# Two-layer trunk: gated recurrence, MLPs, attention, residual additions and layer norms

A Trainium2 kernel in raw Bass, and a series of changes to it. Each change is traced through the code, then its result is given.

The sync engine streams weight blocks into the eight slots of `wst`. The scalar engine copies each block to `wh`, the vector engine writes the remainder to `wl`, each with four slots, and the tensor engine multiplies both parts into PSUM. The semaphores `stage_full`, `wh_done`, `wl_done` and `mm_done` pace that pipeline by block number, and `psum_free` hands the banks back. Between the splits the scalar, vector and GpSimd engines do the convolution, recurrence, gating, attention and normalisation. The norm gains and biases that the vector engine applies to `res` pass through one pair of buffers, `gain_row` and `bias_row`, which `load_rows` fills for each of four norms; the refills wait for `prepped`, and `rows_loaded` counts the fills.

## The inputs

The reference program's inputs, by name, type and shape:

~~~text
x: float32 [1, 256, 2048]
ln_g: float32 [2, 2, 2048]
ln_b: float32 [2, 2, 2048]
mlp_w1: float32 [2, 2048, 8192]
mlp_w2: float32 [2, 8192, 2048]
rg_w_in: float32 [1, 2048, 4096]
rg_conv_w: float32 [1, 4, 2048]
rg_conv_b: float32 [1, 2048]
rg_gate_a_w: float32 [1, 8, 256, 256]
rg_gate_a_b: float32 [1, 8, 256]
rg_gate_x_w: float32 [1, 8, 256, 256]
rg_gate_x_b: float32 [1, 8, 256]
rg_lambda: float32 [1, 2048]
rg_w_out: float32 [1, 2048, 2048]
moba_w_qkv: float32 [1, 2048, 6144]
moba_w_out: float32 [1, 2048, 2048]
rwkv_mu: float32 [0, 6, 2048]
rwkv_w_rkv: float32 [0, 3, 2048, 2048]
rwkv_w0: float32 [0, 2048]
rwkv_w_w1: float32 [0, 2048, 96]
rwkv_w_w2: float32 [0, 96, 2048]
rwkv_a0: float32 [0, 2048]
rwkv_a_w1: float32 [0, 2048, 96]
rwkv_a_w2: float32 [0, 96, 2048]
rwkv_g_w1: float32 [0, 2048, 256]
rwkv_g_w2: float32 [0, 256, 2048]
rwkv_k_k: float32 [0, 2048]
rwkv_k_a: float32 [0, 2048]
rwkv_r_k: float32 [0, 32, 64]
rwkv_lnx_g: float32 [0, 2048]
rwkv_lnx_b: float32 [0, 2048]
rwkv_w_out: float32 [0, 2048, 2048]
pool_w: float32 [0, 4, 512, 512]
pool_scale: float32 [0, 2048]
~~~

## The kernel

This version passes the check below. Parts that the changes do not touch are left out, as marked.

~~~python
from contextlib import ExitStack
import numpy as np
import concourse.bass as bass
from concourse import mybir
F32 = mybir.dt.float32
F32R = mybir.dt.float32r
ALU = mybir.AluOpType
ACT = mybir.ActivationFunctionType
AX_X = mybir.AxisListType.X
P = 128
T = 256
D = 2048
NC = D // P
HALVES = T // P
GROUP = 4
NG = NC // GROUP
COLS = GROUP * P
KCH = 2
BLOCKS = NC // KCH
BLK = KCH * COLS
SPLITS = 4
AHEAD = 4
D_FF = 8192
SLABS = D_FF // D
LRU_BLOCKS = 8
LRU_W = D // LRU_BLOCKS
CONV = 4
LRU_C = 8.0
ROPE_HALF = 16
DEPTH = 2
ALPHA = (2.0 * DEPTH) ** 0.25
LN_EPS = 1e-5
QK_SCALE = 128 ** -0.5
NEG = -1e30
B_U = 0
B_GATES = B_U + NG * BLOCKS
B_G = B_GATES + BLOCKS
B_RO = B_G + NG * BLOCKS
B_MLP0 = B_RO + NG * BLOCKS
B_QKV = B_MLP0 + 2 * SLABS * NG * BLOCKS
B_MO = B_QKV + 3 * NG * BLOCKS
B_MLP1 = B_MO + NG * BLOCKS
B_END = B_MLP1 + 2 * SLABS * NG * BLOCKS
SLAB_BLOCKS = 2 * NG * BLOCKS
T_U, T_G, T_RO, T_MLP0, T_MO, T_MLP1 = 0, 4, 8, 12, 44, 48
R_X, R_CONV, R_RO, R_LN0, R_SQ0, R_LN1, R_ATT, R_LN2, R_SQ1 = 0, 8, 16, 24, 32, 64, 72, 80, 88
AHEAD_X = 2
LATE = AHEAD + BLOCKS - 1
START = AHEAD + 2
NEXT = LATE + 3
STEPS = NC // 2
HELD = BLOCKS - SPLITS
Z_DVE = 2 + NG
C_LNG, C_LNB, C_CONVW, C_CONVB, C_BA, C_BX, C_LAM = 0, 64, 128, 192, 208, 224, 240
def build_trunk(nc, x, ln_g, ln_b, mlp_w1, mlp_w2, rg_w_in, rg_conv_w, rg_conv_b, rg_gate_a_w,
                rg_gate_a_b, rg_gate_x_w, rg_gate_x_b, rg_lambda, rg_w_out, moba_w_qkv, moba_w_out,
                rope, out):
    with ExitStack() as ctx:
        def sb(name, shape, dt=F32):
            return ctx.enter_context(nc.sbuf_tensor(name, shape, dt))
        def sem(name):
            return ctx.enter_context(nc.semaphore(name))
# ... lines 63 to 84 left out
        ps = ctx.enter_context(nc.psum_tensor("ps", [P, 8, 512], F32))
# ... lines 86 to 166 left out
        def banks(half):
            return ps[:, 4 * half:4 * half + 4, :]
        def xt_bank(k):
            return ps[:, 4 + k % 4, :].rearrange("p (c t) -> p c t", t=T)
        def cols_of(w, first):
            return w.rearrange("(b k p) n -> b p k n", k=KCH, p=P)[:, :, :, bass.ds(first, COLS)]
        block = ctx.enter_context(nc.Block())
        @block.sync
        def _(sp):
            def load_block(src, kb, b):
                if b is not None:
                    sp.wait_ge(wl_done, b - (BLOCKS - 1))
                sp.dma_start(wst[:, kb, :].rearrange("p (k n) -> p k n", k=KCH), src)\
                  .then_inc(stage_full[kb], 16)
            def load_turn(w, col, b):
                col = sp.snap(col)
                src = cols_of(w, col)
                for kb in range(BLOCKS):
                    load_block(src[kb], kb, b + kb)
            w_in = rg_w_in[0]
            first = cols_of(w_in, D)
            x_src = x[0].rearrange("(a p) n -> p a n", p=P)
            for kb in range(BLOCKS):
                pair = slice(kb * KCH * P, (kb + 1) * KCH * P)
                sp.dma_start(res[:, :, pair], x_src[:, :, pair]).then_inc(x_loaded[kb], 16)
                load_block(first[kb], kb, None)
            for dst, src in ((f2[0:64, 0:P], ln_g.rearrange("a b (c p) -> (a b c) p", p=P)),
                             (f2[64:128, 0:P], ln_b.rearrange("a b (c p) -> (a b c) p", p=P)),
                             (f2[0:64, P:2 * P], rg_conv_w.rearrange("l k (c p) -> (l k c) p", p=P)),
                             (f2[64:80, P:2 * P], rg_conv_b.rearrange("l (c p) -> (l c) p", p=P)),
                             (f2[80:96, P:2 * P], rg_gate_a_b.rearrange("l n (c p) -> (l n c) p", p=P)),
                             (f2[96:112, P:2 * P], rg_gate_x_b.rearrange("l n (c p) -> (l n c) p", p=P)),
                             (f2[112:128, P:2 * P], rg_lambda.rearrange("l (c p) -> (l c) p", p=P)),
                             (ropet[:, :, :], rope)):
                sp.dma_start(dst, src).then_inc(prm_loaded, 16)
            with sp.Fori(1, NG) as t:
                load_turn(w_in, D + t * COLS, B_U + t * BLOCKS)
            for gb in range(BLOCKS):
                w = (rg_gate_a_w, rg_gate_x_w)[(gb // 2) % 2]
                n0 = (gb // 4) * 4 + (gb % 2) * 2
                sp.wait_ge(wl_done, B_GATES + gb - (BLOCKS - 1))
                sp.dma_start(wst[:, gb, :].rearrange("p (k n) -> p k n", n=LRU_W),
                             w[0, n0:n0 + 2].rearrange("n (k p) v -> p (n k) v", p=P))\
                  .then_inc(stage_full[gb], 16)
            with sp.Fori(0, NG) as t:
                load_turn(w_in, t * COLS, B_G + t * BLOCKS)
            load_turn(rg_w_out[0], 0, B_RO)
            sp.wait_ge(h_ready, NG)
            for g in range(NG):
                cols = slice(g * COLS, (g + 1) * COLS)
                sp.dma_start(res[:, :, cols], x_src[:, :, cols]).then_inc(x_again[g], 16)
            with sp.Fori(1, NG) as t:
                load_turn(rg_w_out[0], t * COLS, B_RO + t * BLOCKS)
            def load_rows(n):
                if n == 0:
                    sp.wait_ge(pair_ready, R_RO + BLOCKS)
                else:
                    sp.wait_ge(prepped, NG * (n + 1))
                for dst, src in ((gain_row, ln_g), (bias_row, ln_b)):
                    sp.dma_start(dst, src[n // 2, n % 2:n % 2 + 1, :].to_broadcast([P, D]))\
                      .then_inc(rows_loaded, 16)
            def load_mlp(layer, b0):
                with sp.Fori(0, SLABS) as s:
                    with sp.Fori(0, NG) as t:
                        load_turn(mlp_w1[layer], s * D + t * COLS,
                                  b0 + s * SLAB_BLOCKS + t * BLOCKS)
                    w2 = mlp_w2[layer].rearrange("(s r) n -> s r n", r=D)
                    with sp.Fori(0, NG) as t:
                        b = b0 + NG * BLOCKS + s * SLAB_BLOCKS + t * BLOCKS
                        slab = sp.snap(s + 0)
                        col = sp.snap(t * COLS)
                        for kb in range(BLOCKS):
                            src = w2[bass.ds(slab, 1), kb * KCH * P:(kb + 1) * KCH * P,
                                     bass.ds(col, COLS)]
                            load_block(src.rearrange("s (k p) n -> p (s k) n", p=P), kb, b + kb)
            load_rows(0)
            load_mlp(0, B_MLP0)
            with sp.Fori(0, NG) as g:
                for part in range(3):
                    load_turn(moba_w_qkv[0], part * D + g * COLS,
                              B_QKV + (3 * g + part) * BLOCKS)
            load_rows(1)
            with sp.Fori(0, NG) as t:
                load_turn(moba_w_out[0], t * COLS, B_MO + t * BLOCKS)
            load_rows(2)
            load_mlp(1, B_MLP1)
            load_rows(3)
            for h in range(HALVES):
                for g in range(NG):
                    sp.wait_ge(out_done, h * NG + g + 1)
                    cols = slice(g * COLS, (g + 1) * COLS)
                    sp.dma_start(out[0, h * P:(h + 1) * P, cols], res[:, h, cols]).then_inc(stored, 16)
            sp.wait_ge(stored, 16 * HALVES * NG)
        @block.gpsimd
        def _(pool):
            pool.memset(ident[:, :], 0.0).then_inc(consts, 1)
            pool.memset(ones[:, :], 1.0 / D).then_inc(consts, 1)
            pool.memset(maskt[:, :], 0.0).then_inc(consts, 1)
            pool.wait_ge(consts, 3)
            pool.affine_select(out=ident[:, :], in_=ident[:, :], compare_op=ALU.not_equal, fill=1.0,
                               base=0, pattern=[[-1, P]], channel_multiplier=1).then_inc(consts, 1)
            for lo, base, n in ((0, 0, P), (P, P, 2 * P)):
                pool.affine_select(out=maskt[:, lo:lo + n], in_=maskt[:, lo:lo + n],
                                   compare_op=ALU.is_ge, fill=NEG, base=base,
                                   pattern=[[-1, n]], channel_multiplier=1).then_inc(consts, 1)
            pool.wait_ge(sig_done, 4)
            for g in range(NG):
                rows = slice(g * GROUP, (g + 1) * GROUP)
                if g >= 1:
                    pool.wait_ge(ui_ready, g)
                pool.tensor_tensor(e1[:, :, :], hid[:, rows, 0, :], hid[:, rows, 1, :], ALU.add)\
                    .then_inc(ui_sum, 1)
                pool.wait_ge(ui_sum, g + 1)
                pool.tensor_tensor(i3[:, rows, :], i3[:, rows, :], e1[:, :, :], ALU.mult)\
                    .then_inc(ui_ready, 1)
            for g in range(NG):
                rows = slice(g * GROUP, (g + 1) * GROUP)
                pool.wait_ge(rec_link, g + 1)
                pool.wait_ge(ui_ready, g + 1)
                pool.tensor_tensor(i3[:, rows, :], i3[:, rows, :], r3[:, rows, :], ALU.mult)\
                    .then_inc(b_ready, 1)
        @block.tensor
        def _(pe):
# ... lines 290 to 304 left out
            def token_step(half, a, c, part, low):
                s = c // KCH % SPLITS
                w = slice(c % KCH * COLS, (c % KCH + 1) * COLS)
                return pe.matmul(banks(half)[:, a, :], hid[:, c, part, a * P:(a + 1) * P],
                                 (wl if low else wh)[:, s, w], start=(c == 0 and part + low == 0),
                                 stop=(c == NC - 1 and low == 1))
            def token_turn(half, b, ready):
                for kb in range(BLOCKS):
                    pe.wait_ge(pair_ready, ready + (kb + 1))
                    pe.wait_ge(wl_done, b + kb + 1)
                    for c in range(kb * KCH, (kb + 1) * KCH):
                        for part, low in ((0, 0), (1, 0), (0, 1)):
                            for a in range(HALVES):
                                mm = token_step(half, a, c, part, low)
                    mm.then_inc(mm_done, 1)
# ... lines 320 to 340 left out
            def pair(src, b, ready, free):
                for j in range(2):
                    pe.wait_ge(psum_free, free + (j - 1))
                    turn(src, j, b + j * BLOCKS, ready)
            def input_pair(k):
                pe.wait_ge(x_loaded[k], 16)
                if k >= 4:
                    pe.wait_ge(pair_ready, R_X + k - 3)
                for q in range(KCH):
                    for h in range(HALVES):
                        c = k * KCH + q
                        mm = pe.transpose(xt_bank(k)[:, q, h * P:(h + 1) * P],
                                          f1[:, h * D + c * P:h * D + (c + 1) * P], ident[:, :])
                mm.then_inc(xt_done, 1)
            def parameters():
                pe.wait_ge(prm_loaded, 16 * 8)
                pe.wait_ge(pair_ready, R_X + 5)
                for k in range(2):
                    mm = pe.transpose(ps[:, 4, k * P:(k + 1) * P], f2[:, k * P:(k + 1) * P], ident[:, :])
                mm.then_inc(prm_t, 1)
            def keep_warm(times, warm_bank=3):
                for _ in range(times):
                    pe.matmul(ps[:, warm_bank, 0:P], ones[:, :], ones[:, :], start=True, stop=True)
# ... lines 364 to 404 left out
            def token_pair(b, ready, free):
                for j in range(2):
                    pe.wait_ge(psum_free, free + (j - 1))
                    token_turn(j, b + j * BLOCKS, ready)
# ... lines 409 to 435 left out
            def out_unit(b, ready, free, n):
                token_pair(b, ready, free)
                last_pair(b + 2 * BLOCKS, ready, free + 2, n)
            def rest_of_norm(n):
                return {kb: lambda kb=kb: norm_pair(n, kb + 3) for kb in range(1, STEPS - 3)}
            def mlp(b0, ready_x, ready_h, free, n):
                pe.wait_ge(psum_free, free - 1)
                turn(xin, 0, b0, ready_x, rest_of_norm(n - 1))
# ... lines 444 to 446 left out
                def w2(s):
                    with pe.Fori(0, NG // 2) as h:
                        token_pair(b0 + NG * BLOCKS + s * SLAB_BLOCKS + h * (2 * BLOCKS),
                                   ready_h + s * (2 * NG), free + NG + s * (2 * NG) + h * 2)
                def w1(s):
                    with pe.Fori(0, NG // 2) as h:
                        pair(xin, b0 + s * SLAB_BLOCKS + h * (2 * BLOCKS), ready_x, free + s * (2 * NG) + h * 2)
# ... lines 454 to 465 left out
            for it in range(NG // 2):
                for j in range(2):
                    g = it * 2 + j
                    X, Y = banks(j), banks(1 - j)
# ... lines 470 to 512 left out
        def _(act):
            def split_hi(b, turn_no, off):
                kb = off % BLOCKS
                act.wait_ge(stage_full[kb], turn_no * 16 + 16 * (off // BLOCKS + 1))
                if not (isinstance(b, int) and b + off < SPLITS):
                    act.wait_ge(mm_done, b + (off - (SPLITS - 1)))
                act.activation(wh[:, off % SPLITS, :], wst[:, kb, :], ACT.Copy).then_inc(wh_done, 1)
            def splits(b, turn_no, lo=AHEAD, hi=AHEAD + BLOCKS):
                for off in range(lo, hi):
                    split_hi(b, turn_no, off)
            def take_hl(half, b, dst, done):
                act.wait_ge(mm_done, b + BLOCKS)
                act.activation(dst, banks(half)[:, :, T:2 * T], ACT.Copy).then_inc(done, 1)
# ... lines 526 to 531 left out
            def conv_hi_part(g):
                act.wait_ge(conv_link, (g + 1) * (CONV - 1))
                act.activation(hid[:, g * GROUP:(g + 1) * GROUP, 0, :], e1[:, :, :], ACT.Copy)\
                   .then_inc(conv_hi, 1)
            def conv_start(g):
                act.wait_ge(psum_free, T_U + g + 1)
                if g >= 1:
                    act.wait_ge(pair_ready, R_CONV + 2 * g)
                for c in range(g * GROUP, (g + 1) * GROUP):
                    tap = C_CONVW + (CONV - 1) * NC + c
                    ins = act.activation(e1[:, c % GROUP, :], u3[:, c, :], ACT.Identity,
                                         scale=prm[:, tap:tap + 1], bias=prm[:, C_CONVB + c:C_CONVB + c + 1])
                ins.then_inc(conv_begun, 1)
            for t in range(NG):
                b = B_U + t * BLOCKS
# ... lines 547 to 554 left out
                splits(b, t, AHEAD + CONV, LATE)
                take_hl(t % 2, b, u3[:, t * GROUP:(t + 1) * GROUP, :], hl_copied)
                splits(b, t, LATE)
            conv_start(NG - 1)
            for gt in range(4):
                splits(B_GATES, B_GATES // BLOCKS, AHEAD + 2 * gt, AHEAD + 2 * gt + 1)
                act.wait_ge(mm_done, B_GATES + 2 * gt + 2)
                dst, bias = ((r3, C_BA), (i3, C_BX))[gt % 2]
                for o in range(8):
                    c = (gt // 2) * 8 + o
                    sg = act.activation(dst[:, c, :], banks(gt % 2)[:, o // 2, (o % 2) * T:(o % 2 + 1) * T],
                                        ACT.Sigmoid, bias=prm[:, bias + c:bias + c + 1])
                sg.then_inc(sig_done, 1)
                if gt == 0:
                    conv_hi_part(NG - 1)
                splits(B_GATES, B_GATES // BLOCKS, AHEAD + 2 * gt + 1, AHEAD + 2 * gt + 2)
            act.wait_ge(sp_ready, 1)
            act.wait_ge(sig_done, 4)
            def decay(g):
                for c in range(g * GROUP, (g + 1) * GROUP):
                    act.activation(u3[:, c, :], r3[:, c, :], ACT.Exp, scale=small[:, 6, c:c + 1])
                for c in range(g * GROUP, (g + 1) * GROUP):
                    th = act.activation(r3[:, c, :], r3[:, c, :], ACT.Tanh, scale=small[:, 7, c:c + 1])
                th.then_inc(tanh_done, 1)
            def root(g):
                act.wait_ge(tanh_done, g + 1)
                act.activation(r3[:, g * GROUP:(g + 1) * GROUP, :], r3[:, g * GROUP:(g + 1) * GROUP, :],
                               ACT.Sqrt).then_inc(rec_root, 1)
            def gelu(g):
                act.wait_ge(psum_free, T_G + g + 1)
                act.activation(acc[:, g * GROUP:(g + 1) * GROUP, :], acc[:, g * GROUP:(g + 1) * GROUP, :],
                               ACT.Gelu_apprx_tanh).then_inc(gelu_done, 1)
            def product_hi(g):
                act.wait_ge(prod_done, g + 1)
                act.activation(hid[:, g * GROUP:(g + 1) * GROUP, 0, :], acc[:, g * GROUP:(g + 1) * GROUP, :],
                               ACT.Copy).then_inc(prod_hi, 1)
            work = (((2, decay, 0), (2, decay, 1)), ((2, decay, 2), (2, decay, 3)),
                    ((1, root, 0), (0, root, 1), (1, root, 2), (1, root, 3), (2, gelu, 0), (0, gelu, 1)),
                    ((0, product_hi, 0), (2, product_hi, 1), (2, gelu, 2), (0, product_hi, 2)))
            for t in range(NG):
                b, no = B_G + t * BLOCKS, B_G // BLOCKS + t
                off = AHEAD
                for n, what, g in work[t]:
                    splits(b, no, off, off + n)
                    off += n
                    what(g)
                splits(b, no, off, LATE)
                take_hl(t % 2, b, acc[:, t * GROUP:(t + 1) * GROUP, :], hl_copied)
                splits(b, no, LATE)
            gelu(NG - 1)
            product_hi(NG - 1)
            splits(b, no, LATE + 1, NEXT)
            def last_pair(b, no, n):
                splits(b, no, START, NEXT)
                b, no = b + BLOCKS, no + 1
                splits(b, no, START, BLOCKS)
                act.wait_ge(ln_var, 2 * n + 1)
                act.activation(std[:, 0:1], mv[:, 0, 1:2], ACT.Sqrt, bias=eps[:, 0:1]).then_inc(ln_root, 1)
                if n < 3:
                    splits(b, no, BLOCKS, BLOCKS + 1)
                    act.wait_ge(ln_inv, 2 * n + 1)
                    act.wait_ge(ln_shift, n + 1)
                    for g in (2, 3):
                        cols = slice(g * COLS, (g + 1) * COLS)
                        act.activation(res[:, 0, cols], res[:, 0, cols], ACT.Identity, scale=rstd[:, 0:1],
                                       bias=shift[:, 0:1]).then_inc(z_act, 1)
                        if g == 2:
                            splits(b, no, BLOCKS + 1, BLOCKS + 2)
                act.wait_ge(ln_var, 2 * n + 2)
                act.activation(std[:, 1:2], mv[:, 1, 1:2], ACT.Sqrt, bias=eps[:, 0:1]).then_inc(ln_root, 1)
                if n == 3:
                    return
                for k in range(STEPS):
                    act.wait_ge(xt_done, STEPS * (n + 1) + k + 1)
                    for q in range(KCH):
                        c = n * NC + k * KCH + q
                        ins = act.activation(norm_t[:, k * KCH + q, :], xt_bank(k)[:, q, :], ACT.Identity,
                                             scale=prm[:, C_LNG + c:C_LNG + c + 1],
                                             bias=prm[:, C_LNB + c:C_LNB + c + 1])
                    ins.then_inc(v_done, 1)
                    if k in (1, 2, 3, 4):
                        off = BLOCKS + 1 + k
                        splits(b, no, off, off + 1)
            def out_unit(b0, n):
                act.activation(tok[:, 1, 0:1], eps[:, 0:1], ACT.Sqrt)
                for j in range(2):
                    splits(b0 + j * BLOCKS, b0 // BLOCKS + j, START, NEXT)
                last_pair(b0 + 2 * BLOCKS, b0 // BLOCKS + 2, n)
            def mlp(b0, sq, n):
                def w1_turn(s, h, j):
                    b = b0 + s * SLAB_BLOCKS + h * (2 * BLOCKS) + j * BLOCKS
                    m = sq + s * NG + h * 2 + j
                    no = b0 // BLOCKS + s * (2 * NG) + h * 2 + j
                    splits(b, no, START, LATE)
                    take_hl(j, b, e1[:, :, :], sq_hl)
                    splits(b, no, LATE, LATE + 1)
                    act.wait_ge(sq_val, m + 1)
                    rows = bass.ds(h * (2 * GROUP) + j * GROUP, GROUP)
                    act.activation(hid[:, rows, 0, :], e2[:, :, :], ACT.Copy).then_inc(sq_hi, 1)
                    splits(b, no, LATE + 1, NEXT)
                def w1_turns(s):
                    with act.Fori(0, NG // 2) as h:
                        for j in range(2):
                            w1_turn(s, h, j)
                def w2_turns(s, h):
                    for j in range(2):
                        b = b0 + NG * BLOCKS + s * SLAB_BLOCKS + h * (2 * BLOCKS) + j * BLOCKS
                        splits(b, b0 // BLOCKS + NG + s * (2 * NG) + h * 2 + j, START, NEXT)
                with act.Fori(0, SLABS - 1) as s:
                    w1_turns(s)
                    with act.Fori(0, NG // 2) as h:
                        w2_turns(s, h)
                s = SLABS - 1
# ... lines 668 to 673 left out
            with act.Fori(0, NG // 2) as it:
                for j in range(2):
# ... lines 676 to 697 left out
                    act.wait_ge(pv_done, g + 1)
                    act.activation(hid[:, bass.ds(g * GROUP, GROUP), 0, :],
                                   banks(j)[:, 2:4, :].rearrange("p b (c t) -> p (b c) t", t=T),
                                   ACT.Copy).then_inc(pv_hi, 1)
                    splits(bv, nv, LATE, NEXT)
            out_unit(B_MO, 2)
            mlp(B_MLP1, SLABS * NG, 3)
        @block.vector
        def _(dve):
            def split_lo(b, off):
                dve.wait_ge(wh_done, b + (off + 1))
                if not (isinstance(b, int) and b + off < SPLITS):
                    dve.wait_ge(mm_done, b + (off - (SPLITS - 1)))
                dve.tensor_tensor(wl[:, off % SPLITS, :], wst[:, off % BLOCKS, :], wh[:, off % SPLITS, :],
                                  ALU.subtract).then_inc(wl_done, 1)
            def splits(b, lo=AHEAD, hi=AHEAD + BLOCKS):
                for off in range(lo, hi):
                    split_lo(b, off)
            def add_hh(half, dst, copied, n):
                dve.wait_ge(copied, n)
                return dve.tensor_tensor(dst, dst, banks(half)[:, :, 0:T], ALU.add)
            for k in range(BLOCKS):
                rows = slice(k * KCH, (k + 1) * KCH)
                dve.wait_ge(xt_hi, k + 1)
                dve.tensor_tensor(xin[:, rows, 1, :], xt_bank(k), xin[:, rows, 0, :], ALU.subtract)\
                   .then_inc(pair_ready, 1)
                split_lo(0, k)
            links = [0]
            def link(ins):
                links[0] += 1
                ins.then_inc(sp_link, 1)
                dve.wait_ge(sp_link, links[0])
            lam = prm[:, C_LAM:C_LAM + NC]
            absl, y, den, s, z, p, neg8, pos4 = (small[:, k, :] for k in range(8))
            def softplus_abs():
                dve.wait_ge(prm_t, 1)
                dve.tensor_copy(prm[:, :], ps[:, 4, 0:256]).then_inc(prm_ready, 1)
                dve.wait_ge(prm_ready, 1)
                link(dve.tensor_scalar(den, lam, -1.0, None, ALU.mult))
                dve.tensor_tensor(absl, lam, den, ALU.max).then_inc(sp_abs, 1)
            def softplus_start():
                dve.wait_ge(sp_exp, 1)
                link(dve.tensor_scalar(den, y, 2.0, None, ALU.add))
                link(dve.reciprocal(den, den))
                link(dve.tensor_tensor(s, y, den, ALU.mult))
                link(dve.tensor_tensor(z, s, s, ALU.mult))
                link(dve.tensor_scalar(p, z, 1.0 / 17, None, ALU.mult))
            def softplus_series():
                for k in range(15, 1, -2):
                    link(dve.scalar_tensor_tensor(out=p, in0=p, scalar=1.0 / k, in1=z, op0=ALU.add,
                                                  op1=ALU.mult))
                link(dve.scalar_tensor_tensor(out=p, in0=p, scalar=1.0, in1=s, op0=ALU.add, op1=ALU.mult))
                link(dve.tensor_scalar(den, lam, -1.0, 0.0, ALU.mult, ALU.max))
                link(dve.scalar_tensor_tensor(out=p, in0=p, scalar=2.0, in1=den, op0=ALU.mult, op1=ALU.add))
                link(dve.tensor_scalar(neg8, p, -LRU_C, None, ALU.mult))
                dve.tensor_scalar(pos4, p, LRU_C / 2, None, ALU.mult).then_inc(sp_ready, 1)
            def conv_step(g, k):
                if k == 1:
                    dve.wait_ge(conv_begun, g + 1)
                else:
                    dve.wait_ge(conv_link, g * (CONV - 1) + k - 1)
                for q in range(GROUP):
                    c = g * GROUP + q
                    col = C_CONVW + (CONV - 1 - k) * NC + c
                    ins = dve.scalar_tensor_tensor(out=e1[:, q, k:T], in0=u3[:, c, 0:T - k],
                                                   scalar=prm[:, col:col + 1], in1=e1[:, q, k:T],
                                                   op0=ALU.mult, op1=ALU.add)
                ins.then_inc(conv_link, 1)
            def conv_lo(g):
                rows = slice(g * GROUP, (g + 1) * GROUP)
                dve.wait_ge(conv_hi, g + 1)
                dve.tensor_tensor(hid[:, rows, 1, :], e1[:, :, :], hid[:, rows, 0, :], ALU.subtract)\
                   .then_inc(pair_ready, 2)
            for t in range(NG):
                b = B_U + t * BLOCKS
                if t:
                    splits(b, AHEAD, AHEAD + 1)
                    for k in range(1, CONV):
                        splits(b, AHEAD + k, AHEAD + k + 1)
                        conv_step(t - 1, k)
                    splits(b, AHEAD + CONV, AHEAD + CONV + 1)
                    conv_lo(t - 1)
                    splits(b, AHEAD + CONV + 1, LATE)
                else:
                    softplus_abs()
                    splits(b, BLOCKS, LATE)
                (lambda: None, softplus_start, softplus_series, lambda: None)[t]()
                add_hh(t % 2, u3[:, t * GROUP:(t + 1) * GROUP, :], hl_copied, t + 1).then_inc(psum_free, 1)
                splits(b, LATE)
            g = NG - 1
            for k in range(1, CONV):
                conv_step(g, k)
            splits(B_GATES, AHEAD, AHEAD + 1)
            conv_lo(g)
            splits(B_GATES, AHEAD + 1)
            def root(g):
                rows = slice(g * GROUP, (g + 1) * GROUP)
                dve.wait_ge(rec_root, g + 1)
                dve.scalar_tensor_tensor(out=r3[:, rows, :], in0=u3[:, rows, :], scalar=1.0,
                                         in1=r3[:, rows, :], op0=ALU.add, op1=ALU.mult).then_inc(rec_link, 1)
            def states(g):
                dve.wait_ge(b_ready, g + 1)
                for c in range(g * GROUP, (g + 1) * GROUP):
                    ins = dve.tensor_tensor_scan(out=r3[:, c, :], data0=u3[:, c, :], data1=i3[:, c, :],
                                                 initial=0.0, op0=ALU.mult, op1=ALU.add)
                ins.then_inc(h_ready, 1)
            def product(g):
                rows = slice(g * GROUP, (g + 1) * GROUP)
                dve.wait_ge(h_ready, g + 1)
                dve.wait_ge(gelu_done, g + 1)
                dve.tensor_tensor(acc[:, rows, :], acc[:, rows, :], r3[:, rows, :], ALU.mult)\
                   .then_inc(prod_done, 1)
            def product_lo(g):
                rows = slice(g * GROUP, (g + 1) * GROUP)
                dve.wait_ge(prod_hi, g + 1)
                dve.tensor_tensor(hid[:, rows, 1, :], acc[:, rows, :], hid[:, rows, 0, :], ALU.subtract)\
                   .then_inc(pair_ready, 2)
            work = ((), (),
                    ((1, root, 0), (0, root, 1), (1, root, 2), (0, root, 3), (1, states, 0), (1, states, 1)),
                    ((0, product, 0), (0, product_lo, 0), (1, states, 2), (0, product, 1), (1, product_lo, 1),
                     (1, states, 3), (0, product, 2), (1, product_lo, 2)))
            for t in range(NG):
                b = B_G + t * BLOCKS
                off = AHEAD
                for n, what, g in work[t]:
                    splits(b, off, off + n)
                    off += n
                    what(g)
                splits(b, off, LATE)
                add_hh(t % 2, acc[:, t * GROUP:(t + 1) * GROUP, :], hl_copied, T_G + t + 1)\
                    .then_inc(psum_free, 1)
                splits(b, LATE)
# ... lines 830 to 832 left out
            def cols_for(g):
                return slice(g * COLS, (g + 1) * COLS)
            def prepare(n, g):
                if n < 0:
                    dve.wait_ge(x_again[g], 16)
                    dve.tensor_scalar(res[:, :, cols_for(g)], res[:, :, cols_for(g)], ALPHA, None, ALU.mult)\
                       .then_inc(prepped, 1)
                else:
                    dve.wait_ge(rows_loaded, 32 * (n + 1))
# ... lines 842 to 847 left out
                    dve.scalar_tensor_tensor(
                        out=res[:, :, cols_for(g)],
                        in0=bias_row[:, cols_for(g)].unsqueeze(1).to_broadcast([P, HALVES, COLS]), scalar=ALPHA,
                        in1=res[:, :, cols_for(g)], op0=ALU.mult, op1=ALU.add).then_inc(prepped, 1)
            def add_turn(half, b, cols):
                dve.wait_ge(mm_done, b + BLOCKS)
                dve.tensor_tensor(res[:, :, cols], res[:, :, cols], banks(half)[:, 0:HALVES, :], ALU.add)\
                   .then_inc(psum_free, 1)
            def statistics(g, free):
                dve.wait_ge(psum_free, free)
                for h in range(HALVES):
                    dve.bn_stats(bnst[:, h, g, :], res[:, h, cols_for(g)]).then_inc(ln_stat, 1)
            def last_turn(b, free, n):
                g = NG - 1
                def add_half(h):
# ... lines 863 to 867 left out
                    if h == 0:
                        ins.then_inc(ln_added, 1)
                        dve.wait_ge(ln_added, n + 1)
                    else:
                        ins.then_inc(psum_free, 1)
                        dve.wait_ge(psum_free, free + 1)
                    dve.bn_stats(bnst[:, h, g, :], res[:, h, cols_for(g)]).then_inc(ln_stat, 1)
                    dve.wait_ge(ln_stat, 8 * n + 7 + h)
                    dve.bn_aggr(mv[:, h, :], bnst[:, h, :, :].rearrange("p g s -> p (g s)")).then_inc(ln_var, 1)
                def inverse(h):
                    dve.wait_ge(ln_root, 2 * n + h + 1)
                    dve.reciprocal(rstd[:, h:h + 1], std[:, h:h + 1]).then_inc(ln_inv, 1)
                    dve.wait_ge(ln_inv, 2 * n + h + 1)
                def z(h, g):
                    dve.tensor_scalar(res[:, h, cols_for(g)], res[:, h, cols_for(g)], mv[:, h, 0:1], rstd[:, h:h + 1],
                                      ALU.subtract, ALU.mult).then_inc(z_dve, 1)
                def split_norm(k):
                    rows = slice(k * KCH, (k + 1) * KCH)
                    dve.wait_ge(v_done, STEPS * n + k + 1)
                    dve.tensor_copy(xin[:, rows, 0, :], norm_t[:, rows, :]).then_inc(x_hi, 1)
                    dve.wait_ge(x_hi, STEPS * n + k + 1)
                    dve.tensor_tensor(xin[:, rows, 1, :], norm_t[:, rows, :], xin[:, rows, 0, :], ALU.subtract)\
                       .then_inc(pair_ready, 1)
                def finish(h):
                    dve.wait_ge(rows_loaded, 32 * 4)
                    for g in range(NG):
                        dve.scalar_tensor_tensor(out=res[:, h, cols_for(g)], in0=res[:, h, cols_for(g)],
                                                 scalar=mv[:, h, 0:1], in1=gain_row[:, cols_for(g)],
                                                 op0=ALU.subtract, op1=ALU.mult).then_inc(out_link, 1)
                    inverse(h)
                    for g in range(NG):
                        dve.wait_ge(out_link, NG * h + g + 1)
                        dve.scalar_tensor_tensor(out=res[:, h, cols_for(g)], in0=res[:, h, cols_for(g)],
                                                 scalar=rstd[:, h:h + 1], in1=bias_row[:, cols_for(g)],
                                                 op0=ALU.mult, op1=ALU.add).then_inc(out_done, 1)
# ... lines 903 to 922 left out
                for k in range(STEPS):
                    split_norm(k)
                    if k < 4:
                        off = BLOCKS + 2 + k
                        splits(b, off, off + 1)
            def out_unit(b0, free, n):
                for t in range(NG):
                    b = b0 + t * BLOCKS
                    prepare(n - 1, t)
                    if t == NG - 1:
                        last_turn(b, free + t, n)
                        return
                    splits(b, START, LATE)
                    dve.wait_ge(prepped, NG * n + t + 1)
                    add_turn(t % 2, b, cols_for(t))
                    splits(b, LATE, NEXT)
                    statistics(t, free + t + 1)
            def mlp(b0, sq, free, n):
                def w1_turn(s, h, j):
                    b = b0 + s * SLAB_BLOCKS + h * (2 * BLOCKS) + j * BLOCKS
                    m = sq + s * NG + h * 2 + j
                    rows = bass.ds(h * (2 * GROUP) + j * GROUP, GROUP)
                    splits(b, START, LATE)
                    add_hh(j, e1[:, :, :], sq_hl, m + 1).then_inc(psum_free, 1)
                    dve.wait_ge(psum_free, free + s * (2 * NG) + h * 2 + (j + 1))
                    dve.scalar_tensor_tensor(out=e2[:, :, :], in0=e1[:, :, :], scalar=0.0, in1=e1[:, :, :],
# ... lines 949 to 954 left out
                def w1_turns(s):
                    with dve.Fori(0, NG // 2) as h:
                        for j in range(2):
                            w1_turn(s, h, j)
                w1_turns(0)
                for t in range(NG):
                    b = b0 + NG * BLOCKS + t * BLOCKS
                    prepare(n - 1, t)
                    splits(b, START, LATE)
                    dve.wait_ge(prepped, NG * n + t + 1)
                    add_turn(t % 2, b, cols_for(t))
                    splits(b, LATE, NEXT)
# ... lines 967 to 992 left out
            with dve.Fori(0, NG // 2) as it:
                for j in range(2):
# ... lines 995 to 1038 left out
                    dve.tensor_tensor(hid[:, rows, 1, :],
                                      banks(j)[:, 2:4, :].rearrange("p b (c t) -> p (b c) t", t=T),
                                      hid[:, rows, 0, :], ALU.subtract).then_inc(pair_ready, 2)
                    splits(bv, LATE, NEXT)
            out_unit(B_MO, T_MO, 2)
            mlp(B_MLP1, SLABS * NG, T_MLP1, 3)
_INS = ["x", "ln_g", "ln_b", "mlp_w1", "mlp_w2", "rg_w_in", "rg_conv_w", "rg_conv_b", "rg_gate_a_w",
        "rg_gate_a_b", "rg_gate_x_w", "rg_gate_x_b", "rg_lambda", "rg_w_out", "moba_w_qkv", "moba_w_out"]
def rope_table():
    inv = np.float32(500000.0) ** (-np.arange(0, 32, 2, dtype=np.float32) / np.float32(32))
    ang = np.arange(T, dtype=np.float32)[None, :] * inv.astype(np.float32)[:, None]
    cos, sin = np.cos(ang).astype(np.float32), np.sin(ang).astype(np.float32)
    return np.stack([np.concatenate([cos, cos]), np.concatenate([-sin, sin])], axis=1)
def kernel(**inputs):
# ... lines 1053 to 1058 left out
    for name, value in given.items():
        a = np.ascontiguousarray(value)
        arrays[f"in_{name}_dram"] = a
        args.append(nc.dram_tensor(f"in_{name}_dram", a.shape, mybir.dt.from_np(a.dtype),
                                   kind="ExternalInput").ap())
    out = nc.dram_tensor("out_dram", (1, T, D), F32, kind="ExternalOutput").ap()
# ... lines 1065 to 1068 left out
~~~

## The check

Each version is built for the chip and then run in the instruction-level simulator with its race detector on. The run must end, and the outputs must be finite and agree with the reference within bounds. A version can fail by a data race (a PSUM bank conflict among them), a semaphore race, a deadlock, NaN or inf, wrong values, a read of memory that it has not written, or a refusal by the build. The simulator fills memory that was never written with NaN and refuses most reads of bytes that still belong to an earlier tile.

## Change 1, to the kernel above

~~~diff
--- before.py
+++ after.py
@@ -248,7 +248,6 @@
             load_rows(1)
             with sp.Fori(0, NG) as t:
                 load_turn(moba_w_out[0], t * COLS, B_MO + t * BLOCKS)
-            load_rows(2)
             load_mlp(1, B_MLP1)
             load_rows(3)
             for h in range(HALVES):
~~~

The change deletes the call `load_rows(2)` from the sync engine's program, so after the `moba_w_out` turns that program goes straight to `load_mlp(1, B_MLP1)` and then to `load_rows(3)`. Two things are to be checked: whether `rows_loaded` can reach every count that `prepare` and `finish` wait for, and whether `gain_row` and `bias_row` hold the intended norm's rows at each read.

Each `load_rows` call issues two DMAs with `.then_inc(rows_loaded, 16)`, so it adds 32. `mlp(B_MLP1, SLABS * NG, T_MLP1, 3)` calls `prepare(n - 1, t)`, whose `dve.wait_ge(rows_loaded, 32 * (n + 1))` asks for 96. Calls 0 and 1 have given 64. The other 32 can come only from `load_rows(3)`, behind `load_mlp(1, B_MLP1)`.

`prepare(2, 0)` stands before the splits of `b` = 488 + 32 = 520, the first of which is block 520 + `START` = 526. The vector engine waits there, so `wl_done` cannot pass 526. `load_block` waits for `b - (BLOCKS - 1)`, so block 534 needs 527 and the sync engine stops, with blocks up to 743 ahead of `load_rows(3)`. That call also needs `prepped` at 16, and only 12 have been counted. The circle is closed.

`src[n // 2, n % 2:n % 2 + 1, :]` gives norm 2 the row [1, 0], while the buffers would still hold norm 1's [0, 1]. That second fault is never met, because the wait precedes the read.

Verdict: it deadlocks.

Result: the version deadlocked.

~~~text
DeadlockException: Deadlock detected!
simulate(): machine quiescent with 30 timeline(s) still parked — deadlock:
  core 0 I-11404: parked on SemWait { wait: SyncWait { sync_type: semaphore, id: 119, ant_name: Some("mm_done"), wait_mode: sem_ge_reg, wait_value: None, wait_reg: Some("Activation_tmp_11401") }, receive_overhead_ns: 8 }
  core 0 I-11407: parked on DeviceAcquire { device: Engine { engine: Activation, component: WAIT_STAGE }, role: OTHER, parts: DeviceParts { mask: 65535, mode: 0 } }
  core 0 I-13912: parked on SemWait { wait: SyncWait { sync_type: semaphore, id: 179, ant_name: Some("rows_loaded"), wait_mode: sem_ge_imm, wait_value: Some(96), wait_reg: None }, receive_overhead_ns: 11 }
[cut]
~~~

## Change 2, to the kernel above

~~~diff
--- before.py
+++ after.py
@@ -588,9 +588,10 @@
                 act.wait_ge(prod_done, g + 1)
                 act.activation(hid[:, g * GROUP:(g + 1) * GROUP, 0, :], acc[:, g * GROUP:(g + 1) * GROUP, :],
                                ACT.Copy).then_inc(prod_hi, 1)
-            work = (((2, decay, 0), (2, decay, 1)), ((2, decay, 2), (2, decay, 3)),
-                    ((1, root, 0), (0, root, 1), (1, root, 2), (1, root, 3), (2, gelu, 0), (0, gelu, 1)),
-                    ((0, product_hi, 0), (2, product_hi, 1), (2, gelu, 2), (0, product_hi, 2)))
+            work = (((1, decay, 0), (2, decay, 1), (2, decay, 2)),
+                    ((1, decay, 3), (2, root, 0), (0, root, 1), (1, root, 2), (1, root, 3)),
+                    ((6, gelu, 0), (0, gelu, 1)),
+                    ((1, product_hi, 0), (1, product_hi, 1), (1, gelu, 2), (1, product_hi, 2)))
             for t in range(NG):
                 b, no = B_G + t * BLOCKS, B_G // BLOCKS + t
                 off = AHEAD
@@ -599,6 +600,7 @@
                     off += n
                     what(g)
                 splits(b, no, off, LATE)
+                act.wait_ge(ui_ready, t + 1)
                 take_hl(t % 2, b, acc[:, t * GROUP:(t + 1) * GROUP, :], hl_copied)
                 splits(b, no, LATE)
             gelu(NG - 1)
~~~

The change redistributes the scalar engine's `decay`, `root`, `gelu` and `product_hi` calls among the splits of the four gate turns, and adds a `ui_ready` wait before each `take_hl` there. Two things are to be checked: whether the new order and the vector engine's unchanged `work` order can meet each other's waits, and whether `ui_ready` reaches `t + 1` without anything the scalar engine issues later.

With `AHEAD` = 4 the new split counts bring `off` to 9, 9, 10 and 8, all below `LATE` = 11, so every block is still split once and in order. `root` needs `tanh_done`, which `decay` raises earlier on the same engine. All four roots now fall in turn 1, before the vector engine's roots in turn 2. The bodies of the moved calls are unchanged, so the waits that order their data stay.

`gelu(0)` and `gelu(1)` follow scalar split 65, which needs `mm_done` at 62, hence vector split 61; of the vector engine's `work` calls only roots 0 and 1 stand ahead of that. Their `psum_free` counts 5 and 6 come from turns 0 and 1. In turn 3 `product_hi(0)` follows split 68, needing vector split 64, done in turn 2. `product(0)` has its `gelu_done` before it. `product_hi(2)` follows `gelu(2)`, which `product(2)` needs, and split 71 needs only vector split 67.

`ui_ready` is raised four times by GpSimd's first loop, which waits for `sig_done` at 4 and its own `ui_sum` and `ui_ready`. The scalar engine passed `act.wait_ge(sig_done, 4)` before these turns, so 1 to 4 arrive without later scalar work.

Verdict: it passes the check.

Result: the version passed the check.

## Change 3, to the kernel above

~~~diff
--- before.py
+++ after.py
@@ -221,12 +221,12 @@
                 if n == 0:
                     sp.wait_ge(pair_ready, R_RO + BLOCKS)
                 else:
-                    sp.wait_ge(prepped, NG * (n + 1))
+                    sp.wait_ge(prepped, NG * n)
                 for dst, src in ((gain_row, ln_g), (bias_row, ln_b)):
                     sp.dma_start(dst, src[n // 2, n % 2:n % 2 + 1, :].to_broadcast([P, D]))\
                       .then_inc(rows_loaded, 16)
-            def load_mlp(layer, b0):
-                with sp.Fori(0, SLABS) as s:
+            def load_mlp(layer, b0, first, last):
+                with sp.Fori(first, last) as s:
                     with sp.Fori(0, NG) as t:
                         load_turn(mlp_w1[layer], s * D + t * COLS,
                                   b0 + s * SLAB_BLOCKS + t * BLOCKS)
@@ -240,7 +240,8 @@
                                      bass.ds(col, COLS)]
                             load_block(src.rearrange("s (k p) n -> p (s k) n", p=P), kb, b + kb)
             load_rows(0)
-            load_mlp(0, B_MLP0)
+            load_mlp(0, B_MLP0, 0, 1)
+            load_mlp(0, B_MLP0, 1, SLABS)
             with sp.Fori(0, NG) as g:
                 for part in range(3):
                     load_turn(moba_w_qkv[0], part * D + g * COLS,
@@ -249,7 +250,8 @@
             with sp.Fori(0, NG) as t:
                 load_turn(moba_w_out[0], t * COLS, B_MO + t * BLOCKS)
             load_rows(2)
-            load_mlp(1, B_MLP1)
+            load_mlp(1, B_MLP1, 0, 1)
+            load_mlp(1, B_MLP1, 1, SLABS)
             load_rows(3)
             for h in range(HALVES):
                 for g in range(NG):
~~~

The change lowers the `prepped` count for which `load_rows` waits from `NG * (n + 1)` to `NG * n`, and issues each `load_mlp` as two calls over consecutive slab ranges. Two things are to be checked: whether the two calls load every slab once with the same `wl_done` thresholds, and whether every `prepare` reading `gain_row` and `bias_row` finishes before the next `load_rows` overwrites them.

`sp.Fori(first, last)` gives `s` = 0, then 1 to 3. Sources and block numbers use that absolute `s`, so each of the 64-block slabs is loaded once, with the threshold `b - (BLOCKS - 1)` it had. This place holds.

`prepare` reaches `prepped` 4, 8, 12 and 16 over four rounds. `load_rows(2)` replaces the rows read by `prepare(1, t)`, complete at 12, but now waits for 8, which `prepare(0, t)` already gave. Ahead of it stand the `moba_w_out` loads, whose last block, 487, needs `wl_done` at 480.

In `out_unit(B_MO, T_MO, 2)` turn 2 has `b` = 472 and splits blocks 478 to 482 after `prepare(1, 2)`. Block 479 brings `wl_done` to 480, while `prepare(1, 3)` is still to come in turn 3. The sync engine can then issue the DMA of `ln_g` into `gain_row`. `prepare(1, 3)` asks `rows_loaded` for no more than 64, met by `load_rows(1)`, so nothing orders its read of columns 1536 to 2047 against that write. The read and the write race.

Verdict: it fails with a data race.

Result: the version failed with a data race.

~~~text
RaceCondition: Single-core race (core 0)
READ(gate) without proper synchronization with prior op WRITE(gate) that updates rows_loaded to 80, but this READ only waited on rows_loaded >= 64. The prior op is SDMA packets on HWDGE queue of SP (qSPDynamicHW) engines 0,1,2,3,4,5,6,7,8,9,10,11,12,13,14,15 (#512 on engine 0).
Prior Instruction I-945 :  SP DMACopy wait:S[prepped]>=8 out=[dt.float32@gate_set:[[4096, 128], [1, 2048]]] in=[dt.float32@in_ln_g_dram_set+4096:[[0, 128], [1, 2048]]] queue=qSPDynamicHW mode=Copy oob_is_err=True cce_op=AluOpType.bypass single_packet=False ant_dge_precooked=True  update:S[rows_loaded]+=16
[cut]
~~~
